# A change to a kernel

A Trainium2 kernel in raw Bass. Each change is traced through the code before it is run; then its result is given, and at the end why.

## The inputs

From the reference program:

~~~python
D_MODEL = 1024
BATCH = 1
SEQ = 256
DEPTH = 2
N_MIXERS = 2
Q_BLOCK = 128
ROPE_THETA = 10000.0
NORM_EPS = 1e-6
DIFF_HEAD_DIM = 64
DIFF_HEADS = D_MODEL // (2 * DIFF_HEAD_DIM)
DIFF_QK_WIDTH = DIFF_HEADS * 2 * DIFF_HEAD_DIM
DIFF_V_DIM = 2 * DIFF_HEAD_DIM
DIFF_V_WIDTH = DIFF_HEADS * DIFF_V_DIM
MLA_NOPE = 128
MLA_ROPE = 64
MLA_QK_DIM = MLA_NOPE + MLA_ROPE
MLA_V = 128
MLA_HEADS = D_MODEL // MLA_V
MLA_Q_LORA = 3 * D_MODEL // 8
MLA_KV_LORA = D_MODEL // 4
MLA_A_WIDTH = MLA_Q_LORA + MLA_KV_LORA + MLA_ROPE
N_GROUPS = 8
EXPERTS_PER_GROUP = 8
N_EXPERTS = N_GROUPS * EXPERTS_PER_GROUP
TOP_K = 2
EXPERT_FF = D_MODEL // 4
DEPTH_2 = 1
HEAD_DIM = 64
N_HEADS_SWA = D_MODEL // (2 * HEAD_DIM)
N_KV_SWA = max(1, N_HEADS_SWA // 4)
N_HEADS_FOX = D_MODEL // (2 * HEAD_DIM)
WINDOW = 128
BLOCK = 128
D_FF = ((8 * D_MODEL // 3 + 127) // 128) * 128
CONV_WIDTH = 3
EPS = 1e-6
NEG = -1e30
Q_A = N_HEADS_SWA * HEAD_DIM
KV_A = N_KV_SWA * HEAD_DIM
F_B = N_HEADS_FOX
def setup_inputs(seed=0):
    out = dict(first_inputs(seed))
    for name, value in second_inputs(seed + 1).items():
        if name != "x":
            out[name + "_2"] = value
    return out
def setup_inputs(seed=0):
    import zlib
    import numpy as np
    out = dict(_drawn_inputs(seed))
    spreads = {}
    factors = {'diff_lambda_k2': 4.106,
     'mla_q_a_norm': 5.603,
     'mla_kv_a_norm': 2.992,
     'mla_q_norm': 7.694,
     'mla_k_norm': 5.313,
     'moe_b_group': 3.882,
     'moe_b_expert': 3.93,
     'b_ada_2': 3.371,
     'g_attn_2': 7.717,
     'b_f_2': 3.42,
     'sinks_2': 170.309,
     'g_mlp_2': 4.803,
     'conv_b_2': 8.0}
    for name, (base, spread) in spreads.items():
        noise = np.random.default_rng([zlib.crc32(name.encode()), seed]).standard_normal(out[name].shape)
        drawn = base * np.exp(spread * noise) if base else spread * noise
        out[name] = __import__('jax').numpy.asarray(drawn.astype(out[name].dtype))
    for name, factor in factors.items():
        out[name] = (out[name] * factor).astype(out[name].dtype)
    return out
~~~

## The kernel

This version passes the check below. Parts that the changes do not touch are left out, as marked.

~~~python
import math
from contextlib import ExitStack
import numpy as np
import concourse.bass as bass
from concourse import mybir
ALU = mybir.AluOpType
ACT = mybir.ActivationFunctionType
F32 = mybir.dt.float32
I32 = mybir.dt.int32
AX = mybir.AxisListType.X
P = 128
S = 256
# ... lines 13 to 36 left out
HEADS = 8
# ... lines 38 to 75 left out
    before = (np.arange(P)[:, None] < np.arange(P)[None, :]).astype(np.float32)
# ... lines 77 to 81 left out
def build(nc, t, out):
    with ExitStack() as ctx:
# ... lines 84 to 93 left out
        def shared(kind, total):
            if kind not in counted_up:
                counted_up[kind] = [ctx.enter_context(nc.semaphore(kind)), 0]
            signal = Signal(*counted_up[kind])
            counted_up[kind][1] += total
            return signal
        X = sb("X", [P, TT, D])
        hn = sb("hn", [P, TT, D])
        hT = sb("hT", [P, DC, S])
        ring = sb("ring", [P, RING, UNIT])
        A = sb("A", [P, 8192])
# ... lines 105 to 107 left out
        stat = sb("stat", [P, 512])
# ... lines 109 to 113 left out
        ident, ones, before = at["ident"], at["ones"], at["before"]
# ... lines 115 to 191 left out
        def norm_stage(tile_ready, gain, shift=None, extra=(), late_root=False):
            st = Stage()
            squares, rooted = shared("norm_squares", TT), shared("norm_rooted", TT)
            scaled = shared("norm_scaled", 0 if late_root else TT)
            turned, out_v, out_a = shared("norm_turned", 2 * TT), shared("norm_out_v", 4 * TT), shared("norm_out_a", 4 * TT)
            ssq, rstd = stat[:, 0:TT], stat[:, 2:2 + TT]
            def square(act, tt):
                tile_ready(act, tt)
                nc.scalar.activation(hn[:, tt, :], X[:, tt, :], ACT.Square,
                                     accum_out=ssq[:, tt:tt + 1]).then_inc(squares.sem, 1)
# ... lines 202 to 295 left out
        class OutStage:
            def __init__(self, blocks, add_to, heads_norm=None, gain=None):
                self.blocks, self.add_to, self.heads_norm, self.gain = blocks, add_to, heads_norm, gain
                self.summed, self.added = shared("block_summed", 2), shared("block_added", 2 * TT)
                self.turned = shared("turn_done", 4)
                self.out_v, self.out_a = shared("turn_out_v", TT), shared("turn_out_a", TT)
# ... lines 302 to 378 left out
            def vector(self, dve, i):
                if self.heads_norm:
                    if i in (HEADS - 2, 2 * HEADS - 2):
                        self.heads_norm(dve, i // HEADS, 0)
                    if i == HEADS + 1:
                        self.heads_norm(dve, 0, 1)
                if i == (HEADS + 2 if self.heads_norm else HEADS):
                    self.evac_heads(dve, 0, 1)
                if i == 2 * HEADS - 1:
                    self.add(dve, 0, 0)
# ... lines 389 to 392 left out
        def project_stage(name, ready, lhs, blocks, evac, fold=None, sbanks=(0, 1, 2, 3), turn_next=None, parted=None,
                          column=None):
            st = Stage()
            copied = shared("product_copied", TT * len(blocks))
# ... lines 397 to 400 left out
            def tensor(pe):
                for n, (w, parts) in enumerate(blocks):
# ... lines 403 to 431 left out
            for n, (w, parts) in enumerate(blocks):
# ... lines 433 to 440 left out
            def drain(eng):
                for n, (w, parts) in enumerate(blocks):
# ... lines 443 to 463 left out
        def turn_stage(name, ready, jobs, scalar_only=False, fill_ready=None, bank0=4):
# ... lines 465 to 467 left out
            turned, out_v, out_a = (shared("turn_done", len(fills)), shared("turn_out_v", by_scalar.count(False)),
                                    shared("turn_out_a", by_scalar.count(True)))
            def left(eng, f):
                (eng.wait_ge(*(out_a if by_scalar[f] else out_v)(by_scalar[0:f + 1].count(by_scalar[f]))))
            def tensor(pe):
                ready(pe)
                for f, fill in enumerate(fills):
# ... lines 475 to 478 left out
                    for k, (src, w, dst, scale) in enumerate(fill):
# ... lines 480 to 483 left out
            def evac(eng, scalar):
                for f, fill in enumerate(fills):
# ... lines 486 to 488 left out
                    for k, (src, w, dst, scale) in enumerate(fill):
# ... lines 490 to 499 left out
            def vector(dve):
                evac(dve, False)
# ... lines 502 to 509 left out
        def attention_stage(name, ready, heads, scale, bias, out, filler=None, mix=False, sink=0, squares=None,
# ... lines 511 to 515 left out
            scored, masked, maxed = (shared("head_scored", maps * items), shared("head_masked", maps * items),
                                     shared("head_maxed", TT * sink))
            exped, mixed, turned = (shared("head_exped", items), shared("head_mixed", items if mix else 0),
                                    shared("head_turned", items))
            copied, summed, stored = (shared("head_copied", items), shared("head_summed", items),
                                      shared("head_stored", items))
            nmax, den, rden, dsink = (stat[:, a:a + 6].rearrange("p (b m) -> p b m", b=3) for a in (16, 24, 32, 40))
# ... lines 523 to 529 left out
            def tensor(pe):
                ready(pe)
                def score(i):
# ... lines 533 to 537 left out
                    for m in range(maps):
                        pairs = heads[h][0][m]
                        for j, (q, k) in enumerate(pairs):
# ... lines 541 to 589 left out
            def vector(dve):
                def mask(i):
# ... lines 592 to 594 left out
                    for m in range(maps):
                        over_scale = bias(i, m, dve)
                        dve.wait_ge(*scored(maps * i + m + 1))
                        nc.vector.tensor_tensor_reduce(
                            out=SC[:, i % 3, m, 0:w], in0=scores(i, m)[:, 0:w], in1=over_scale, scale=-scale,
                            scalar=3e38, op0=ALU.add, op1=ALU.min, accum_out=nmax[:, i % 3, m:m + 1]).then_inc(masked.sem, 1)
# ... lines 601 to 647 left out
            def scalar(act):
                def exps(i):
# ... lines 650 to 652 left out
                    for m in range(maps):
                        if h >= sink:
                            act.wait_ge(*masked(maps * i + m + 1))
                        x = nc.scalar.activation(SC[:, i % 3, m, 0:w], SC[:, i % 3, m, 0:w], ACT.Exp, scale=-1.0,
                                                 bias=nmax[:, i % 3, m:m + 1], accum_out=den[:, i % 3, m:m + 1])
# ... lines 658 to 690 left out
        def start_sync(sp):
# ... lines 692 to 709 left out
            for k, name in enumerate(("q1", "k1", "q2", "k2")):
# ... lines 711 to 743 left out
        def setup_vector(dve):
# ... lines 745 to 749 left out
            nc.vector.tensor_reduce(lam[:, 0:2], pr, AX, ALU.add).then_inc(lam_dot.sem, 1)
# ... lines 751 to 759 left out
        nsink = stat[:, 48:56]
        def fold_rope(which):
            for qk in range(2):
                g = BC[:, 384 + 64 * qk:448 + 64 * qk] if which == 0 else qk_gain[:, qk, NOPE:MLA_QK]
                for tt in range(TT):
                    dv.done(nc.vector.tensor_tensor(gtab[:, qk, 0, tt, :], rope_tab[:, 0, tt, :], g, ALU.mult))
                    dv.done(nc.vector.tensor_tensor(gtab[:, qk, 1, tt, 0:32], rope_tab[:, 1, tt, 0:32], g[:, 32:64],
                                                    ALU.mult))
                    dv.done(nc.vector.tensor_tensor(gtab[:, qk, 1, tt, 32:64], rope_tab[:, 1, tt, 32:64], g[:, 0:32],
# ... lines 769 to 778 left out
        p1_sq, p1_ss, p1_rs = shared("head_sq", 8), shared("head_ss", 8), shared("head_rs", 8)
        sq1 = hn[:, 0, :].rearrange("p (b n) -> p b n", b=2)
        rot1 = hn[:, 1, :].rearrange("p (b n) -> p b n", b=2)
        def square_qk(act, n):
            if n >= 4:
                return
            for tt in range(TT):
# ... lines 786 to 789 left out
                nc.scalar.activation(sq1[:, j % 2, :], qk_rows[:, tt, n * NB:(n + 1) * NB], ACT.Square).then_inc(p1_sq.sem, 1)
        p1 = project_stage("p1", n1.tile, lambda c, tt: hT[:, c, tt * P:(tt + 1) * P], in_blocks, copy_qkv,
                           square_qk, turn_next=lambda pe: n1.turn(pe, 1), parted=first_half_in, column=n1.column)
        def rotate(dve, x, g, w, n_groups, qk, tt, t1, t2):
            cs = gtab[:, qk, 0, tt, :].unsqueeze(1).broadcast_to([P, n_groups, ROT])
            sn0 = gtab[:, qk, 1, tt, 0:32].unsqueeze(1).broadcast_to([P, n_groups, 32])
            sn1 = gtab[:, qk, 1, tt, 32:64].unsqueeze(1).broadcast_to([P, n_groups, 32])
# ... lines 797 to 801 left out
        def rope_vector(dve):
            for n in range(4):
                for tt in range(TT):
# ... lines 805 to 807 left out
                    nc.vector.tensor_reduce(stat[:, 64 + 8 * (j % 2):72 + 8 * (j % 2)],
                                            sq1[:, j % 2, :].rearrange("p (g d) -> p g d", d=ROT), AX,
# ... lines 810 to 814 left out
                    r = stat[:, 80 + 8 * (j % 2):88 + 8 * (j % 2)].unsqueeze(2).broadcast_to([P, 8, ROT])
                    dv.done(nc.vector.tensor_tensor(x, t1, r, ALU.mult))
            nc.vector.tensor_copy(stat[:, 8:9], stat[:, 64:65]).then_inc(p1_qk.sem, 1)
        def rope_gpsimd(pool):
            for j in range(8):
                pool.wait_ge(*p1_ss(j + 1))
                a, b = 64 + 8 * (j % 2), 80 + 8 * (j % 2)
                po.done(nc.gpsimd.tensor_scalar(stat[:, 96:104], stat[:, a:a + 8], 1.0 / ROT, EPS, ALU.mult, ALU.add))
                nc.gpsimd.tensor_tensor(stat[:, b:b + 8], stat[:, 96:104], half[:, 0:8], ALU.pow).then_inc(p1_rs.sem, 1)
        qkT = BC[:, 0:8192].rearrange("p (j s) -> p j s", s=S)
        jobs = []
        for h in range(HEADS):
            for qk in range(2):
                jobs.append((lambda tt, c0=qk * D + h * P: qk_rows[:, tt, c0:c0 + P], P, qkT[:, 2 * h + qk, :], None))
# ... lines 829 to 831 left out
        class Conditioning:
            def __init__(self, g0, g1, heads, at_bank):
# ... lines 834 to 837 left out
                self.copied = shared("mod_copied", total)
                self.stored = shared("mod_stored", 16 * total)
# ... lines 840 to 875 left out
        n_sq, n_rs, n_out = shared("sum_sq", TT * HEADS), shared("sum_rs", TT * HEADS), shared("sum_out", 4)
# ... lines 877 to 883 left out
        def sub_squares(act, i):
# ... lines 885 to 887 left out
            nc.scalar.activation(sub_sq[:, i % 2, :], hn[:, tt, h * P:(h + 1) * P], ACT.Square,
                                 accum_out=stat[:, 64 + i:65 + i]).then_inc(n_sq.sem, 1)
        def sub_norm(dve, tt, g):
# ... lines 891 to 893 left out
            nc.vector.tensor_tensor(o, o, stat[:, 80 + first:84 + first].unsqueeze(2).broadcast_to([P, 4, P]),
                                    ALU.mult).then_inc(n_out.sem, 1)
        def sub_gpsimd(pool):
            for i in range(TT * HEADS):
                pool.wait_ge(*n_sq(i + 1))
                ss = stat[:, 64 + i:65 + i]
                po.done(nc.gpsimd.tensor_scalar(ss, ss, 1.0 / P, EPS, ALU.mult, ALU.add))
                nc.gpsimd.tensor_tensor(stat[:, 80 + i:81 + i], ss, half[:, 0:1], ALU.pow).then_inc(n_rs.sem, 1)
# ... lines 902 to 910 left out
        def moe(layer, name, x_ready, x_free, rows_free, slots_free, filler, after_norm=None,
# ... lines 912 to 916 left out
            table_in, logits, gexp, gexp_in = (shared("table_in", 48), shared("logits", 1), shared("gexp", 2),
                                               shared("gexp_in", 1))
            picked, counted, ranked = shared("picked", 1), shared("counted", 2), shared("ranked", 1)
            rank_spread, ordered = shared("rank_spread", 1), shared("ordered", 1)
            diagonal, replicated, overflow = shared("diagonal", 1), shared("replicated", 1), shared("overflow", 1)
            one_hot, gathered = shared("one_hot", BLOCKS), shared("gathered", 2 * BLOCKS)
            tokens_v, tokens_a = shared("tokens_v", BLOCKS), shared("tokens_a", BLOCKS)
            exped, hid_ready, h_turned = (shared("gate_exped", BLOCKS), shared("hid_ready", BLOCKS),
                                          shared("hid_turned", BLOCKS))
            hT_ready, share_ready = shared("hidT_ready", BLOCKS), shared("share_ready", BLOCKS)
            hn_ready = shared("hn_ready", TT)
            rows_v, rows_a, last_share = shared("rows_v", BLOCKS), shared("rows_a", BLOCKS), shared("last_share", 1)
            VSTEPS = 7
            vstep = shared("block_step", VSTEPS * BLOCKS - 2)
            summed, added = shared("moe_summed", 4), shared("moe_added", 4)
# ... lines 932 to 980 left out
            restart = stat[:, 432:448]
# ... lines 982 to 984 left out
            def first_of(dst, values, top):
                dv.done(nc.vector.tensor_reduce(top, values, AX, ALU.max))
# ... lines 987 to 1000 left out
            def tensor(pe):
# ... lines 1002 to 1038 left out
                def gate_up(cap, weights, second_half=None):
                    for part in range(2):
                        ws = [u.rearrange("p (c f) -> p c f", c=DC) for u in weights[part]]
                        for c in range(DC):
                            if second_half and part == 0 and c == DC // 2:
                                second_half()
                            for q, u in enumerate(ws):
# ... lines 1046 to 1053 left out
                def down(cap, weights):
                    ws = [u.rearrange("p (c n) -> p c n", c=2) for u in weights]
                    for nb in range(2):
                        for c in range(2):
                            for q, u in enumerate(ws):
# ... lines 1059 to 1162 left out
            def vector(dve):
# ... lines 1164 to 1177 left out
                dv.done(nc.vector.tensor_reduce(e_logits, masked.rearrange("p t g e -> p t e g"), AX, ALU.add))
# ... lines 1179 to 1193 left out
                def columns():
                    dv.done(nc.vector.tensor_tensor(of_choice, oh, place_in.unsqueeze(1).broadcast_to([P, 2, TT, E]), ALU.mult))
                    dv.done(nc.vector.tensor_reduce(col, of_choice, AX, ALU.add))
# ... lines 1197 to 1237 left out
                dv.done(nc.vector.tensor_reduce(rank, hot_row, AX, ALU.add))
# ... lines 1239 to 1261 left out
                dv.done(nc.vector.tensor_reduce(g_sum, g_dist, AX, ALU.add))
# ... lines 1263 to 1269 left out
                dv.done(nc.vector.tensor_reduce(tmp[0:1, E:E + 1], tmp[0:1, 0:E], AX, ALU.max))
# ... lines 1271 to 1316 left out
                with dve.If(over > 0):
# ... lines 1318 to 1329 left out
                    wait(nc.vector.tensor_reduce(col, of_choice, AX, ALU.add))
# ... lines 1331 to 1357 left out
            def scalar(act):
# ... lines 1359 to 1365 left out
                nc.scalar.activation(stat[:, 9:10], half[:, 0:1], ACT.Copy).then_inc(f_down.sem, 1)
# ... lines 1367 to 1436 left out
            def gpsimd(pool):
# ... lines 1438 to 1443 left out
                nrm.root(pool)
                if after_norm:
                    after_norm(pool)
                pool.wait_ge(*overflow(1))
                pool.wait_ge(*rows_v(BLOCKS))
                over = pool.value_load(over_i[0:1, 0:1], min_val=0, max_val=S)
                with pool.If(over > 0):
                    with pool.Fori(0, E) as e:
                        pool.wait_ge(*f_down(e * WINDOWS + 1))
                        for k, w in enumerate((gate_w, up_w, down_w)):
                            pool.dma_start(f_weights[:, k * 2048:(k + 1) * 2048],
                                           w[bass.ds(e, 1), :, :].rearrange("e (p c) n -> p (e c n)", p=P)
                                           ).then_inc(f_full.sem, 16)
            def tile_done(eng, tt):
                eng.wait_ge(*added(2 * (tt + 1)))
            st.tensor, st.vector, st.scalar, st.gpsimd, st.sync = tensor, vector, scalar, gpsimd, sync
            st.product, st.add, st.ready = product, add, tile_done
            return st
        cond2 = Conditioning(1, 2, 8, 1)
        m1_base = len(units)
        def scored_by(stage, maps, item):
            return lambda eng: eng.wait_ge(*stage.scored(maps * (item + 1)))
        def a1_left(eng):
            a1.ready(eng)
            eng.wait_ge(*n_sq(TT * HEADS))
        first_half, second_half = scored_by(a1, 2, HEADS + 3), scored_by(a1, 2, 2 * HEADS - 1)
        m1 = moe(0, "m1", o1.ready, a1_left, t1.ready,
                 [(0, t1.ready), (1, t1.ready), (2, first_half), (3, second_half)], cond2)
        m1_units = (m1_base, m1_base + 3 * E)
        n2 = norm_stage(m1.ready, gains[:, 0, 1, :], late_root=True)
        A_WIDTH = MLA_Q + MLA_KV + ROT
        def copy_a(eng, n, tt, ps):
            n2.have_root(eng)
            return nc.scalar.activation(hn[:, tt, n * NB:n * NB + ps.shape[1]], ps, ACT.Copy, scale=n2.rstd[:, tt:tt + 1])
        pe_zeroed = sem("pe_zeroed")
        a_sq, a_rs = shared("sum_sq", 4), shared("sum_rs", 2)
        a_parts = [(0, MLA_Q), (MLA_Q, MLA_Q + MLA_KV)]
        def latent_scalar(act, k):
            a, b = a_parts[k]
            act.wait_ge(*pa.copied(2 * k + 2))
            for tt in range(TT):
                nc.scalar.activation(BC[:, k * 1024 + tt * 512:k * 1024 + tt * 512 + b - a], hn[:, tt, a:b], ACT.Square,
                                     accum_out=stat[:, 64 + 2 * k + tt:65 + 2 * k + tt]).then_inc(a_sq.sem, 1)
        pa = project_stage("pa", n2.tile, hT_lhs, square_units(t["mla_w_a"][0], A_WIDTH), copy_a, latent_scalar,
                           turn_next=lambda pe: n2.turn(pe, 1), column=n2.column)
        def latent_gpsimd(pool):
            pool.wait_ge(*pe_zeroed(1))
            for k, (a, b) in enumerate(a_parts):
                pool.wait_ge(*a_sq(2 * k + 2))
                r = stat[:, 448 + 2 * k:450 + 2 * k]
                po.done(nc.gpsimd.tensor_scalar(r, stat[:, 64 + 2 * k:66 + 2 * k], 1.0 / (b - a), EPS, ALU.mult, ALU.add))
                nc.gpsimd.tensor_tensor(r, r, half[:, 0:TT], ALU.pow).then_inc(a_rs.sem, 1)
        cT = BC[:, 8192:8192 + 5 * S].rearrange("p (c s) -> p c s", c=5)
        t3 = turn_stage("t3", lambda pe: pe.wait_ge(*pa.copied(2)),
                        [(lambda tt, c=c: hn[:, tt, c:MLA_Q:3], P, cT[:, c, :], mla_gain[:, c:c + 1]) for c in range(3)] +
                        [(lambda tt, c=c: hn[:, tt, MLA_Q + c:MLA_Q + MLA_KV:2], P, cT[:, 3 + c, :],
                          mla_gain[:, 3 + c:4 + c]) for c in range(2)],
                        fill_ready=lambda pe, f: pe.wait_ge(*pa.copied(2 if f == 0 else 4)))
        q_l = A[:, 0:3072].rearrange("p (t h d) -> p t h d", t=TT, h=HEADS)
        k_l = A[:, 3072:6144].rearrange("p (t h d) -> p t h d", t=TT, h=HEADS)
        v_l = A[:, 6144:8192].rearrange("p (t h d) -> p t h d", t=TT, h=HEADS)
        def copy_q(eng, n, tt, ps):
            eng.wait_ge(*a_rs(1))
            return nc.scalar.activation(q_l[:, tt, 2 * n:2 * n + 2, :], ps.rearrange("p (h d) -> p h d", h=2), ACT.Copy,
                                        scale=stat[:, 448 + tt:449 + tt])
        def copy_kv(eng, n, tt, ps):
            kv = ps.rearrange("p (h d) -> p h d", h=2)
            eng.wait_ge(*a_rs(2))
            r = stat[:, 450 + tt:451 + tt]
            nc.scalar.activation(k_l[:, tt, 2 * n:2 * n + 2, 0:NOPE], kv[:, :, 0:NOPE], ACT.Copy, scale=r)
            return nc.scalar.activation(v_l[:, tt, 2 * n:2 * n + 2, :], kv[:, :, NOPE:], ACT.Copy, scale=r)
        pq = project_stage("pq", lambda pe, tt: t3.ready(pe), lambda c, tt: cT[:, c, tt * P:(tt + 1) * P],
                           square_units(t["mla_w_qb"][0], 1536, kc=3, per=3, nb=2 * MLA_QK), copy_q,
                           lambda act, n: heads_scalar(act, (2 * n, 2 * n + 1)))
        kv_src = t["mla_w_kvb"][0].rearrange("(p c) n -> p c n", c=2)
        kv_blocks = []
        for n in range(2):
            u = plan(lambda a: a.rearrange("p (c n) -> p c n", c=2), kv_src[:, :, n * 1024:(n + 1) * 1024])
            for hf in range(2):
                kv_blocks.append((NB, [(u, lambda a, hf=hf: a.rearrange("p (c n) -> p c n", c=2)[:, :, hf * NB:(hf + 1) * NB],
# ... lines 1524 to 1530 stand in the diff
        L_HEADS = 2
        l_spare = (hn[:, :, :].rearrange("p t d -> p (t d)"), hT[:, :, :].rearrange("p c s -> p (c s)"))
        def l_squares(j):
            return l_spare[j % 2][:, 0:L_HEADS * MLA_QK].rearrange("p (h d) -> p h d", h=L_HEADS)
        def heads_scalar(act, items):
            for j in items:
                x, qk, tt = l_items[j]
# ... lines 1538 to 1550 stand in the diff
                nc.gpsimd.tensor_tensor(stat[:, b:b + n], mean, half[:, 0:n], ALU.pow).then_inc(l_rs.sem, 1)
        def heads_vector(dve):
            for tt in range(TT):
                nc.vector.tensor_copy(k_l[:, tt, :, NOPE:], hn[:, tt, MLA_Q + MLA_KV:A_WIDTH].unsqueeze(1)
                                      .broadcast_to([P, HEADS, ROT])).then_inc(l_pe.sem, 1)
# ... lines 1556 to 1571 stand in the diff
                nc.vector.tensor_tensor(x[:, :, 0:NOPE], x[:, :, 0:NOPE], r.broadcast_to([P, n, NOPE]), ALU.mult)
                nc.vector.tensor_tensor(x[:, :, NOPE:], t1_, r.broadcast_to([P, n, ROT]),
                                        ALU.mult).then_inc(l_qk.sem, 1)
                dve.wait_ge(*l_qk(j + 1))
        nopeT = BC[:, 0:16 * S].rearrange("p (h k s) -> p h k s", h=HEADS, k=2)
        peT = BC[:, 16 * S:32 * S].rearrange("p (h k s) -> p h k s", h=HEADS, k=2)
        def l_turn(name, x, k, **how):
            jobs = []
            for h in range(HEADS):
# ... lines 1581 to 1587 stand in the diff
            pool.wait_ge(*n2.rooted(TT))
            nc.gpsimd.memset(BC[ROT:P, 16 * S:32 * S], 0.0).then_inc(pe_zeroed.sem, 1)
        def l_turned(pe):
            pe.wait_ge(*pe_zeroed(1))
            t4q.ready(pe)
            t4k.ready(pe)
        def latent_head(h):
            pairs = [(lambda tt, x=x: x[:, h, 0, tt * P:(tt + 1) * P], lambda k0, k1, x=x: x[:, h, 1, k0:k1])
                     for x in (nopeT, peT)]
            return [pairs], lambda kt, m: v_l[:, kt, h, :]
        o2 = OutStage(square_units(t["mla_w_out"][0], D, order="(c p)"), add_x)
        a2 = attention_stage("a2", l_turned, [latent_head(h) for h in range(HEADS)], MLA_QK ** -0.5, causal_bias, o2)
        cond3 = Conditioning(2, 3, 8, 1)
        m2_base = len(units)
        def rows_turned(eng):
            t4q.ready(eng)
            t4k.ready(eng)
        first_half_2, second_half_2 = scored_by(a2, 1, HEADS + 3), scored_by(a2, 1, 2 * HEADS - 1)
        m2 = moe(1, "m2", o2.ready, a2.ready, rows_turned,
                 [(0, first_half_2), (2, first_half_2), (1, second_half_2), (3, second_half_2)], cond3, lambda pool: conditioning_gpsimd(pool),
                 lambda dve: conditioning_vector(dve))
        m2_units = (m2_base, m2_base + 3 * E)
        mod_in, mod_ready = sem("mod_in"), sem("mod_ready")
        b_cols = stat[:, 256:288].rearrange("p (k c) -> p k c", k=4)
        MOD = (0, 1, 3, 4)
        def conditioning_gpsimd(pool):
            cond3.ready(pool)
            for k, m in enumerate(MOD):
                pool.dma_start(modc[:, k, :], mod_dram[m * D:(m + 1) * D].rearrange("(p c) -> p c", c=DC)
                               ).then_inc(mod_in.sem, 16)
                pool.dma_start(b_cols[:, k, :], t["b_ada_2"][m * D:(m + 1) * D].rearrange("(p c) -> p c", c=DC)
                               ).then_inc(mod_in.sem, 16)
        def conditioning_vector(dve):
            dve.wait_ge(*mod_in(16 * 8))
            dv.done(nc.vector.tensor_tensor(modc[:, :, :], modc[:, :, :], b_cols, ALU.add))
            for k in range(2):
                dv.done(nc.vector.tensor_scalar(modc[:, 2 * k + 1, :], modc[:, 2 * k + 1, :], 1.0, None, ALU.add))
                i = nc.vector.tensor_tensor(modc[:, 2 * k + 1, :], modc[:, 2 * k + 1, :], gains2[:, k, :], ALU.mult)
            i.then_inc(mod_ready.sem, 1)
            dve.wait_ge(*mod_ready(1))
        n3 = norm_stage(m2.ready, modc[:, 1, :], shift=modc[:, 0, :], extra=[(mod_ready, 1)])
        z = A[:, 0:TT * HYB_IN].rearrange("p (t n) -> p t n", t=TT)
        QA, KA, VA, QB, KB, VB, FB = 0, 512, 640, 768, 1280, 1792, 2304
        in_src = t["w_in_2"].rearrange("(p c) n -> p c n", c=DC)
        def wide_unit(a):
            return a.rearrange("p (c n) -> p c n", c=DC)
        def z_unit(col):
            return plan(wide_unit, in_src[:, :, col:col + 2 * P])
        z_blocks = square_units(t["w_in_2"], 264, col0=VB + 2 * P)
        z_blocks.append((2 * P, [(z_unit(VB), wide_unit, DC, False)]))
        kv_unit = z_unit(KA)
        z_blocks.append((P, [(kv_unit, lambda a: wide_unit(a)[:, :, P:], DC, True)]))
        z_at = (VB + 2 * P, VB, VA)
        def copy_z(eng, n, tt, ps):
            return nc.scalar.activation(z[:, tt, z_at[n]:z_at[n] + ps.shape[1]], ps, ACT.Copy)
        pz = project_stage("pz", n3.tile, hT_lhs, z_blocks, copy_z, turn_next=lambda pe: n3.turn(pe, 1),
                           column=n3.column)
        kT = BC[:, 0:6 * S].rearrange("p (j s) -> p j s", s=S)
        qT = BC[:, 6 * S:14 * S].rearrange("p (j s) -> p j s", s=S)
        turned_units = [kv_unit] + [z_unit(col) for col in (QA, QA + 2 * P, QB, QB + 2 * P, KB, KB + 2 * P)]
        z_out_v, z_out_a = sem("z_out_v"), sem("z_out_a")
        def z_left(eng, f):
            eng.wait_ge(*(z_out_a if f % 2 else z_out_v)(f // 2 + 1))
        def channel_bank(f):
            return bank[(2, 3, 0, 1, 2, 3, 2)[f]]
        def channel_block(pe, f, b):
            u = turned_units[f]
            unit_here(pe, u)
            w = wide_unit(slot(u))
            for c in range(DC):
                i = nc.tensor.matmul(channel_bank(f)[:, b * S:(b + 1) * S], w[:, c, b * P:(b + 1) * P],
                                     hT[:, c, :], start=(c == 0), stop=(c == DC - 1))
            if f == 0 or b == 1:
                i.then_inc(unit_done.sem, 1)
        def channels_tensor(pe):
            for f in range(5):
                if f < 4:
                    pe.wait_ge(*pz.copied(4 if f < 2 else 6))
                else:
                    z_left(pe, f - 4)
# ... lines 1668 to 1683 left out
            def vector(self, dve, i):
                if i == 2:
                    channels_evac(dve, 6)
# ... lines 1687 to 1710 left out
        fox = stat[:, 288:288 + 5 * TT * HEADS].rearrange("p (k t h) -> p k t h", k=5, t=TT)
# ... lines 1712 to 1915 left out
        def mlp_vector(dve):
# ... lines 1917 to 1920 left out
            for j in range(PAIRS):
                for h in range(2):
# ... lines 1923 to 1936 left out
                    if h == 0:
                        dve.wait_ge(*raw_used(2 * j + 1))
                        nc.vector.tensor_copy(stat[:, 14:15], stat[:, 64:65]).then_inc(g_conv.sem, 1)
# ... lines 1940 to 1952 left out
        last_sq, last_rs, result = shared("sum_sq", 2), shared("sum_rs", 2), sem("result")
        def last_scalar(act):
            for tt in range(TT):
                act.wait_ge(*out_added(2 * tt + 2))
                nc.scalar.activation(hn[:, tt, :], X[:, tt, :], ACT.Square,
                                     accum_out=stat[:, tt:tt + 1]).then_inc(last_sq.sem, 1)
        def last_gpsimd(pool):
            for tt in range(TT):
                pool.wait_ge(*last_sq(tt + 1))
                r = stat[:, 2 + tt:3 + tt]
                po.done(nc.gpsimd.tensor_scalar(r, stat[:, tt:tt + 1], 1.0 / D, EPS, ALU.mult, ALU.add))
                nc.gpsimd.tensor_tensor(r, r, half[:, 0:1], ALU.pow).then_inc(last_rs.sem, 1)
        def last_scale(dve, tt):
            dve.wait_ge(*out_added(2 * tt + 2))
            dve.wait_ge(*last_rs(tt + 1))
            nc.vector.scalar_tensor_tensor(out=hn[:, tt, :], in0=X[:, tt, :], scalar=stat[:, 2 + tt:3 + tt], in1=g_fin,
                                           op0=ALU.mult, op1=ALU.mult).then_inc(result.sem, 1)
        block = ctx.enter_context(nc.Block())
        final_out = sem("final_out")
        @block.sync
        def _(sp):
            def load(first, last):
                for u in range(first, last):
                    load_unit(sp, u)
            start_sync(sp)
            load(4, m1_units[0])
            m1.sync(sp)
            load(m1_units[1], m2_units[0])
            m2.sync(sp)
            load(m2_units[1], len(units))
            for tt in range(TT):
                sp.wait_ge(*result(tt + 1))
                sp.dma_start(out[0, tt * P:(tt + 1) * P, :], hn[:, tt, :]).then_inc(final_out.sem, 16)
            sp.wait_ge(*final_out(16 * TT))
        @block.gpsimd
        def _(pool):
            po.eng = pool
            po.done(nc.gpsimd.memset(half[:, :], -0.5))
            n1.root(pool)
            rope_gpsimd(pool)
            sub_gpsimd(pool)
            m1.gpsimd(pool)
            n2.root(pool)
            rotary_zero_gpsimd(pool)
            latent_gpsimd(pool)
            heads_gpsimd(pool)
            m2.gpsimd(pool)
            n3.root(pool)
            tables_gpsimd(pool)
            gate1_gpsimd(pool)
            bias_gpsimd(pool)
            n4.root(pool)
            gate2_gpsimd(pool)
            last_gpsimd(pool)
        @block.scalar
        def _(act):
            act.dma_start(ident, t["constants"][:, 0:P]).then_inc(x_in[0].sem, 16)
            for tt in range(TT):
                n1.square(act, tt)
                n1.evac(act, tt, 1)
            setup_scalar(act)
            p1.drain(act)
            t1.scalar(act)
            a1.scalar(act)
            close_scalar(act, m1.norm)
            m1.scalar(act)
            close_scalar(act, n2)
            pa.drain(act)
            t3.scalar(act)
            pq.drain(act)
            pkv.drain(act)
            t4q.scalar(act)
            t4k.scalar(act)
            a2.scalar(act)
            close_scalar(act, m2.norm)
            m2.scalar(act)
            close_scalar_ahead(act, n3)
            pz.drain(act)
            forget_scalar(act)
            for f in (1, 3):
                channels_evac(act, f)
            a3.scalar(act)
            close_scalar(act, n4)
            mlp_scalar(act)
            last_scalar(act)
        @block.vector
        def _(dve):
            dv.eng = dve
            nc.vector.memset(pT[:, 0:NB], 0.0).then_inc(cleared.sem, 1)
            for tt in range(TT):
                n1.evac(dve, tt, 0)
            setup_vector(dve)
            rope_vector(dve)
            t1.vector(dve)
            a1.vector(dve)
            close_vector_late(dve, o1, m1.norm)
            m1.vector(dve)
            close_vector_late(dve, m1, n2, first_added=False)
# ... lines 2051 to 2056 stand in the diff
            m2.vector(dve)
            close_vector_ahead(dve, m2, n3)
            forget_vector(dve)
            gate_vector(dve, 0)
            a3.vector(dve)
            close_vector(dve, o3, n4)
            mlp_vector(dve)
        @block.tensor
        def _(pe):
            pe.wait_ge(*cleared(1))
            def multiply_cleared():
                nc.tensor.matmul(bank[3][:, :], pT[:, 0:P], pT[:, 0:NB], start=True, stop=True)
            for _ in range(2):
                multiply_cleared()
            n1.turn(pe, 0)
            multiply_cleared()
            p1.tensor(pe)
            t1.tensor(pe)
            a1.tensor(pe)
            close_tensor(pe, o1, m1.norm)
            m1.tensor(pe)
            close_tensor_short(pe, m1, n2)
            pa.tensor(pe)
            t3.tensor(pe)
            pq.tensor(pe)
            pkv.tensor(pe)
            t4q.tensor(pe)
            t4k.tensor(pe)
            a2.tensor(pe)
            close_tensor(pe, o2, m2.norm)
            m2.tensor(pe)
            close_tensor_short(pe, m2, n3)
            pz.tensor(pe)
            channels_tensor(pe)
            a3.tensor(pe)
            close_tensor(pe, o3, n4)
            mlp_tensor(pe)
INPUTS = ["x", "attn_norm", "ffn_norm", "diff_w_in", "diff_q_norm", "diff_k_norm", "diff_lambda_q1",
          "diff_lambda_k1", "diff_lambda_q2", "diff_lambda_k2", "diff_subln", "diff_w_out", "mla_w_a",
          "mla_q_a_norm", "mla_kv_a_norm", "mla_w_qb", "mla_w_kvb", "mla_q_norm", "mla_k_norm", "mla_w_out",
          "moe_w_group", "moe_b_group", "moe_w_expert", "moe_b_expert", "moe_w_gate", "moe_w_up", "moe_w_down",
          "c_2", "w_ada_2", "b_ada_2", "g_attn_2", "w_in_2", "b_f_2", "sinks_2", "w_out_2", "g_mlp_2", "w_up_2",
          "conv_w_2", "conv_b_2", "w_down_2", "g_final_2"]
def kernel(**inputs):
    import concourse.bacc as bacc
    from concourse.bass_utils import run_bass_kernel_spmd
    nc = bacc.Bacc("TRN2", target_bir_lowering=False, num_devices=1)
    arrays, tensors = {}, {}
    for name in INPUTS:
        a = np.ascontiguousarray(inputs[name])
        arrays["in_" + name] = a
        tensors[name] = nc.dram_tensor("in_" + name, a.shape, mybir.dt.from_np(a.dtype), kind="ExternalInput").ap()
    arrays["in_constants"] = shape_constants()
    tensors["constants"] = nc.dram_tensor("in_constants", arrays["in_constants"].shape, F32,
                                          kind="ExternalInput").ap()
    out = nc.dram_tensor("out_0", (1, S, D), F32, kind="ExternalOutput").ap()
    build(nc, tensors, out)
    r = run_bass_kernel_spmd(nc, [arrays], core_ids=[0])
    return r.results[0]["out_0"]
~~~

## The check

Each version is built for the chip and then run in the instruction-level simulator with its race detector on. The run must end, and the outputs must be finite and agree with the reference within bounds. A version can fail by a data race, a semaphore race, a deadlock, NaN or inf, wrong values, a read of memory that it has not written, or a refusal by the build. The simulator fills memory that was never written with NaN and refuses most reads of bytes that still belong to an earlier tile.

## Change 1, to the kernel above

~~~diff
--- before.py
+++ after.py
@@ -1524,7 +1524,7 @@
                                         2, hf == 0)]))
         def q_left(pe, tt):
             pe.wait_ge(*pq.copied(8))
-        l_sq, l_ss, l_rs = shared("head_sq", 16), shared("head_ss", 16), shared("head_rs", 16)
+        l_sq, l_rs = shared("head_sq", 16), shared("head_rs", 16)
         l_pe, l_qk = sem("l_pe"), sem("l_qk")
         l_items = [(x[:, tt, 2 * n:2 * n + 2, :], qk, tt) for qk, x in enumerate((q_l, k_l))
                    for n in range(4) for tt in range(TT)]
@@ -1538,13 +1538,17 @@
                 act.wait_ge(*l_pe(2))
                 act.wait_ge(*(pkv if qk else pq).copied(j % 8 // 2 * 2 + 2))
                 if j >= 2:
-                    act.wait_ge(*l_ss(j - 1))
-                nc.scalar.activation(l_squares(j), x, ACT.Square).then_inc(l_sq.sem, 1)
+                    act.wait_ge(*l_rs(j - 1))
+                for h in range(L_HEADS):
+                    at_sum = 64 + 8 * (j % 2) + h
+                    i = nc.scalar.activation(l_squares(j)[:, h, :], x[:, h, :], ACT.Square,
+                                             accum_out=stat[:, at_sum:at_sum + 1])
+                i.then_inc(l_sq.sem, 1)
         pkv = project_stage("pkv", q_left, lambda c, tt: cT[:, 3 + c, tt * P:(tt + 1) * P], kv_blocks, copy_kv,
                             lambda act, n: heads_scalar(act, (8 + 2 * n, 9 + 2 * n)))
         def heads_gpsimd(pool):
             for j in range(len(l_items)):
-                pool.wait_ge(*l_ss(j + 1))
+                pool.wait_ge(*l_sq(j + 1))
                 a, b, n = 64 + 8 * (j % 2), 80 + 8 * (j % 2), L_HEADS
                 mean = stat[:, a + 32:a + 32 + n]
                 po.done(nc.gpsimd.tensor_scalar(mean, stat[:, a:a + n], 1.0 / MLA_QK, EPS, ALU.mult, ALU.add))
@@ -1556,16 +1560,7 @@
             dve.wait_ge(*l_pe(2))
             n = L_HEADS
             t1_, t2_ = (a[:, 1536:1536 + n * ROT].rearrange("p (h d) -> p h d", h=n) for a in l_spare)
-            def sums(j):
-                dve.wait_ge(*l_sq(j + 1))
-                if j >= 2:
-                    dve.wait_ge(*l_rs(j - 1))
-                nc.vector.tensor_reduce(stat[:, 64 + 8 * (j % 2):64 + 8 * (j % 2) + n], l_squares(j), AX,
-                                        ALU.add).then_inc(l_ss.sem, 1)
             for j, (x, qk, tt) in enumerate(l_items):
-                if tt == 0:
-                    sums(j)
-                    sums(j + 1)
                 rotate(dve, x[:, :, NOPE:], None, ROT, n, qk, tt, t1_, t2_)
                 dve.wait_ge(*l_rs(j + 1))
                 r = stat[:, 80 + 8 * (j % 2):80 + 8 * (j % 2) + n].unsqueeze(2)
@@ -1581,7 +1576,7 @@
                 jobs.append((lambda tt, h=h: x[:, tt, h, 0:NOPE], P, nopeT[:, h, k, :], mla_gain[:, 5 + k:6 + k]))
                 jobs.append((lambda tt, h=h: x[:, tt, h, NOPE:], ROT, peT[0:ROT, h, k, :], None))
             return turn_stage(name, lambda pe: pe.wait_ge(*l_qk(8 * k + 8)), jobs, **how)
-        t4q = l_turn("t4q", q_l, 0, scalar_only=True)
+        t4q = l_turn("t4q", q_l, 0)
         t4k = l_turn("t4k", k_l, 1, bank0=6)
         def rotary_zero_gpsimd(pool):
             m1.ready(pool, 1)
@@ -2051,6 +2046,7 @@
             fold_rope(1)
             t3.vector(dve)
             heads_vector(dve)
+            t4q.vector(dve)
             t4k.vector(dve)
             a2.vector(dve)
             close_vector_late(dve, o2, m2.norm)
~~~

### Trace

1. Hunks in order.
 - Hunk 1: drops `l_ss` (16 counts of "head_ss"); `l_sq` and `l_rs` keep 16 each.
 - Hunk 2, ScalarE: item j now waits `l_rs(j - 1)`. One Square over 2x192 becomes two over 192, each with `accum_out` into stat column 64 + 8*(j%2) + h; the increment sits on the second.
 - Hunk 2, GpSimd: item j waits `l_sq(j + 1)` in place of `l_ss(j + 1)`. It reads stat a = 64 + 8*(j%2), writes mean at a + 32, and writes b = 80 + 8*(j%2).
 - Hunk 3, VectorE: the whole `sums` block goes, with its waits `l_sq(j + 1)` and `l_rs(j - 1)` and its increment of `l_ss`.
 - Hunk 4: `t4q` loses `scalar_only=True`; its fills are split between ScalarE and VectorE.
 - Hunk 5: `t4q.vector(dve)` goes in before `t4k.vector(dve)`.

2. Does any count break with `l_ss` gone? `shared` hands out a base and adds the total, so dropping both the total and the increments leaves later bases consistent. No printed line still names `l_ss`. `l_sq` gets one increment per item, 16 in all, matching the declared 16. This closes.

3. Are the new operands legal and complete? `x` is a [P, 2, 192] view, so `x[:, h, :]` is [P, 192], as is `l_squares(j)[:, h, :]`. `accum_out` is a [P, 1] fp32 SBUF column, the form also used in `sub_squares`. The columns are 64, 65 for even j and 72, 73 for odd j, exactly those that GpSimd reads at `stat[:, a:a + n]` with n = 2. Only the second Square increments; the Trainium skill states that ScalarE's queue is strict FIFO, and the neighbouring `copy_kv` already publishes two activations through one increment. The bytes GpSimd reads are written under the right addresses.

4. Can ScalarE overwrite sums too soon? Item 2 writes columns 64, 65 after `l_rs(1)`. That increment is on item 0's pow, which follows the `po.done` tensor_scalar that read columns 64, 65. Item 3 waits `l_rs(2)` for columns 72, 73, and item 15 waits `l_rs(14)`, item 13's pow. The square scratch has no reader any more, and its rewrites, by one engine, are ordered by the same `l_rs` waits: `l_rs(j - 1)` follows GpSimd's wait for item j-2's Squares. The sum columns are protected.

5. Is the result column b protected? The writer is `nc.gpsimd.tensor_tensor(stat[:, b:b + n], mean, half[:, 0:n], ALU.pow).then_inc(l_rs.sem, 1)`. The reader is VectorE: `dve.wait_ge(*l_rs(j + 1))`, then `r = stat[:, 80 + 8 * (j % 2):...]`, used in the two multiplies, the second raising `l_qk`. Item 0 and item 2 share columns 80, 81; items 1 and 3 share 88, 89. So GpSimd's item-2 write must come after VectorE's item-0 multiplies.

6. How the old code ordered that: GpSimd item 2 waited `l_ss(3)`, raised by `sums(2)` on VectorE. The loop called `sums(2)` at the top of item 2, after item 0 and item 1 had each ended with `dve.wait_ge(*l_qk(j + 1))`. So `l_ss(3)` implied that the multiplies of items 0 and 1 were complete. The deleted block carried this write-after-read order as well as the sum.

7. Does anything in the new code replace it? Tracing item 2:
 - GpSimd waits `l_sq(3)`, raised by ScalarE item 2.
 - ScalarE item 2 waits `l_rs(1)` (GpSimd's own pow of item 0) and `pq.copied(4)` (2 // 2 * 2 + 2).
 - `pq.copied` is raised by `copy_q`, which runs on ScalarE and waits `a_rs(1)`, from GpSimd.
 - PE for `pq` waits `t3.ready`, which VectorE serves in `t3.vector`, before `heads_vector`.
 - `l_pe(2)` is raised at the start of `heads_vector`, before item 0's rotate.

 None of these depends on `l_qk` or on any VectorE instruction inside the item loop. `heads_gpsimd` goes straight from its wait to the arithmetic, and `po.done` concerns GpSimd itself. The lines around `rotate` and the interior of `project_stage` are partly left out, but `rotate` is VectorE code and could not hold GpSimd back.

8. Running it by time: after `fold_rope(1)` and `t3.vector`, VectorE does the two `k_l` copies and then a rotate of several instructions with completion waits per item. ScalarE needs two 192-element Squares per item, and GpSimd two tiny instructions. GpSimd can thus write item 2's roots to columns 80, 81 while VectorE is still in item 0's rotate, or between its two multiplies. A middle trip is the same: item 9's pow into 88, 89 needs only `l_sq(10)`, hence `l_rs(8)`, against VectorE's read for item 7. For the last, item 15 against item 13. From item 2 to item 15 each write is unordered with the read two items earlier.

9. Could the VectorE wait itself save it? `dve.wait_ge(*l_rs(1))` is a lower bound; it also passes at 3 or more, so it orders the read after item 0's write but never before item 2's. The suspicion is not closed: two engines touch the same SBUF bytes unordered, one of them writing. If the overwrite lands first, item 0 is scaled with item 2's roots, giving finite wrong q values.

10. Remaining places. VectorE now evacuates part of `t4q`, after `heads_vector`, into `nopeT` and `peT[0:ROT]`, BC columns 0 to 8191. `cT` begins at 8192, and `pe_zeroed` covers partitions 64 up only. Gated by `l_qk(8)`, the turns follow the Squares that used BC as scratch. ScalarE and VectorE both serve `t4q` then `t4k`, in PE's order, so no cycle shows. `left` counts each engine's fills through `by_scalar`; the bank choice is in left-out lines. No deadlock arises in the heads chain: ScalarE needs GpSimd's item j-2, which needs ScalarE's item j-2 only.

11. Weighing: the sums path, counts and operands hold. The lost write-after-read order on stat columns 80, 81 and 88, 89 stands on every schedule as an unordered pair, and the race detector meets it before outputs are compared. Wrong values are the second possibility, should the detector not object. The forecast is a data race.

Verdict before the run: it fails with a data race (chance of passing: 5 in 100).

### Result

The version failed with a data race.

~~~text
RaceCondition: Single-core race (core 0)
WRITE(hn) without proper synchronization with prior op READ(hn) which is Activation instruction #263, but this WRITE is only synchronized with Activation instructions through #261.
Prior Instruction I-2629 : ACT Activation out=[dt.float32@BC_set+1536:[[10240, 128], [1, 256]], dt.float32@stat_set+67:[[512, 128], [1, 1]]] in=[dt.float32@hn_set+1408:[[2048, 128], [1, 256]], 0, 1, 0] func=ActivationFunctionType.Square  update:S[sum_sq]++1
Current Instruction I-4074 : DVE TensorTensor wait:S[l_pe]>=2 out=[dt.float32@hn_set+1536:[[2048, 128], [1, 128]]] in=[dt.float32@A_set+128:[[8192, 128], [192, 2], [1, 64]], dt.float32@gtab_set:[[512, 128], [0, 2], [1, 64]]] op=AluOpType.mult 
~~~

## Trying a fix

The message pairs item 0's first write of `t1_` on VectorE (hn columns 1536 to 1663, wait `l_pe` only) with `latent_scalar`'s Square for k = 1, tt = 1: hn 1408 to 1663 (1024 + 384, width 256), sum in stat 67. VectorE is ordered only through Activation #261, the Square is #263. The deleted `sums` waited `l_sq(j + 1)` before `rotate`, behind that Square in ScalarE's order. It also ordered `rotate`'s read of `q_l` after `copy_q`; A+128 in the message is such an operand. `l_rs(j + 1)` now comes only after `rotate`. The repair waits `l_sq(j + 1)` before `rotate`, leaving GpSimd's roots free to overlap it. Separately, steps 5 to 9 hold: GpSimd item j must wait `l_qk(j - 1)` before overwriting the roots of item j - 2.

~~~diff
--- before.py
+++ after.py
@@ -1550,4 +1550,6 @@
             for j in range(len(l_items)):
                 pool.wait_ge(*l_sq(j + 1))
+                if j >= 2:
+                    pool.wait_ge(*l_qk(j - 1))
                 a, b, n = 64 + 8 * (j % 2), 80 + 8 * (j % 2), L_HEADS
                 mean = stat[:, a + 32:a + 32 + n]
@@ -1562,4 +1564,5 @@
             t1_, t2_ = (a[:, 1536:1536 + n * ROT].rearrange("p (h d) -> p h d", h=n) for a in l_spare)
             for j, (x, qk, tt) in enumerate(l_items):
+                dve.wait_ge(*l_sq(j + 1))
                 rotate(dve, x[:, :, NOPE:], None, ROT, n, qk, tt, t1_, t2_)
                 dve.wait_ge(*l_rs(j + 1))
~~~

`l_sq(1)` follows the latent Square and the `q_l` copies, so `rotate` is ordered after both. `l_qk(j - 1)` follows both multiplies of item j - 2, which protects the two pairs of root columns. Neither wait changes a count or space. No cycle arises, since item j waits only for Squares of item j and multiplies of item j - 2. The remaining risk is the new VectorE share of `t4q`, whose bank choice and evacuation lines are left out. Chance of passing: 87 in 100.

The patched version passed the check.

The pass confirms the two waits together; neither was run alone, and nothing ran on a chip. The patch cures the reported fault and keeps the change. It gives up `rotate` running beside its own item's Squares, and GpSimd running past VectorE's multiplies. The forecast's "the `q_l` copies" is too wide: item 0's Squares wait `pq.copied(2)`, block 0's two copies; later items' own `l_sq` waits cover theirs.

## Why change 1 failed

An engine's read, or its write to reused scratch, has to be ordered after the other engine's last write or read of those bytes. Before the change `sums(0)` gave that order through `l_sq(1)`: ScalarE's queue is strict FIFO by the Trainium skill. The skill also calls unsynced concurrent access to the same memory a real hazard. On a chip the latent Square can read `t1_` scratch in place of latents, and `rotate` can read stale q.

The root columns need the same rule.

The trace in hindsight. The class was right but the reported pair was missed: the trace rested on stat columns 80, 81 and 88, 89, the message on hn. Step 6 decided it, following only the `l_ss`/`l_qk` order through `sums`; the deleted `l_sq` wait was never tested for what VectorE's scratch and `q_l` reads needed.

Step 11 is false in one clause: "the race detector meets it before outputs are compared", said of the stat pair; the detector stopped on hn.

The stat race follows from printed code, yet no message names it, and it was not run alone. The patched version's pass settles step 10's doubt about `t4q` on VectorE, for the simulator only; step 10 left its banks to omitted lines.

To carry over. When a block is deleted from an engine's queue, take each deleted wait and each deleted increment in turn. List every later access that it ordered, on that engine or on the engines that waited for the increment, scratch writes included, and see that another wait still orders each one that needs it.
